# A change to a kernel

A Trainium2 kernel in raw Bass. Each change is traced through the code before it is run; then its result is given, and at the end why.

## The inputs

From the reference program:

~~~python
D_MODEL = 1024
BATCH = 1
SEQ = 512
DEPTH = 2
GRID_W = 64
CTX_LEN = 256
N_MIXERS = 2
BLK = 128
WINDOW = 128
ROPE_BASE = 10000.0
EPS = 1e-6
NEG_INF = -1e30
A_HEADS = 16
A_KV_HEADS = 4
A_GROUP = A_HEADS // A_KV_HEADS
A_HEAD_DIM = 64
A_WIDTH = A_HEADS * A_HEAD_DIM
A_KV_WIDTH = A_KV_HEADS * A_HEAD_DIM
A_IN = A_WIDTH + 2 * A_KV_WIDTH + A_WIDTH
B_HEADS = 16
B_NOPE = 64
B_ROPE = 32
B_V = 64
B_Q_RANK = 256
B_KV_RANK = 128
B_WIDTH = B_HEADS * B_V
B_IN = B_Q_RANK + B_KV_RANK + B_ROPE + B_WIDTH
CHUNK = 64
HEAD_DIM = 64
ROPE_THETA = 10000.0
A_Q_HEADS = (D_MODEL // 2) // HEAD_DIM
A_KV_HEADS_2 = A_Q_HEADS // 4
A_WINDOW = 128
A_PREV_CHUNKS = A_WINDOW // CHUNK
B_KEY_DIM = 128
B_VAL_DIM = 128
B_HEADS_2 = (D_MODEL // 2) // B_VAL_DIM
B_BLOCK = 32
C_HEADS = D_MODEL // HEAD_DIM
C_PREV_CHUNKS = 8
REL_CLIP = 128
D_FF = 2816
CONV_WIDTH = 3
A_Q_DIM = A_Q_HEADS * HEAD_DIM
A_KV_DIM = A_KV_HEADS_2 * HEAD_DIM
B_QK_DIM = B_HEADS_2 * B_KEY_DIM
ODD_IN = 3 * C_DIM
def setup_inputs(seed=0):
    out = dict(first_inputs(seed))
    for name, value in second_inputs(seed + 1).items():
        if name != "x":
            out[name + "_2"] = value
    return out
def setup_inputs(seed=0):
    import zlib
    import numpy as np
    out = dict(_drawn_inputs(seed))
    spreads = {}
    factors = {'norm_g_0': 4.621,
     'a_sinks_0': 8.0,
     'norm_g_1': 7.003,
     'b_q_norm_1': 8.0,
     'b_kv_norm_1': 4.59,
     'even_sinks_2': 8.0,
     'hgrn_norm_w_2': 3.477,
     'ffn_conv_b_2': 3.54}
    for name, (base, spread) in spreads.items():
        noise = np.random.default_rng([zlib.crc32(name.encode()), seed]).standard_normal(out[name].shape)
        drawn = base * np.exp(spread * noise) if base else spread * noise
        out[name] = __import__('jax').numpy.asarray(drawn.astype(out[name].dtype))
    for name, factor in factors.items():
        out[name] = (out[name] * factor).astype(out[name].dtype)
    return out
~~~

## The kernel

This version passes the check below. Parts that the changes do not touch are left out, as marked.

~~~python
from contextlib import ExitStack
import numpy as np
import concourse.bass as bass
from concourse import mybir
F32 = mybir.dt.float32
BF16 = mybir.dt.bfloat16
F32R = mybir.dt.float32r
U8 = mybir.dt.uint8
U32 = mybir.dt.uint32
ALU = mybir.AluOpType
ACT = mybir.ActivationFunctionType
AX_X = mybir.AxisListType.X
# ... lines 13 to 44 left out
    def mark(self, *key):
        self.n += 1
        self.values[(self.name, key)] = self.n
        return self.sem, 1
# ... lines 49 to 53 left out
def build(nc, d, out, band_dram, values, final):
    ctx = ExitStack()
    with ctx:
        def sb(name, shape, dt=F32):
            return ctx.enter_context(nc.sbuf_tensor(name, shape, dt))
        def signal(name):
            return Signal(ctx.enter_context(nc.semaphore(name)), name, values, final)
        ps = ctx.enter_context(nc.psum_tensor("ps", [P, 8, 512], F32))
# ... lines 62 to 69 left out
        SQR = AR + 18688
# ... lines 71 to 82 left out
        BC = over("BC", SQR, 512)[:, :]
        OT = over("OT", SQR + 512, 512)[:, :]
        TMP = over("TMP", SQR, 4 * 512)[:, :].rearrange("p (a b) -> p a b", b=512)
        VR = over("VR", SQR, 4 * P)[:, :].rearrange("p (t c) -> p t c", c=P)
        HM = over("HM", SQR + 512, P)
        MROW = over("MROW", SQR + 3 * 512, 256)
        maskf = over("maskf", SQR + 1024, 512)[:, :]
        def arena_r(name, offset, n, width=S):
            return over(name, AR + offset, n * width, F32R)[:, :].rearrange("p (k r) -> p k r", r=width)
        a_oh, a_ol = arena_r("a_oh", 0, 8, R), arena_r("a_ol", 10752, 8, R)
        e_oh = [arena_r("e_oh0", 0, 4), arena_r("e_oh1", 7680, 4)]
        e_ol = [arena_r("e_ol0", 9728, 4), arena_r("e_ol1", 11776, 4)]
        o_oh, o_ol = arena_r("o_oh", 0, 8), arena_r("o_ol", 4096, 8)
        PK = KC * R + 6 * S
        a_kh = over("a_kh", PK, 4 * R, F32R)[:, :].rearrange("p (j r) -> p j r", r=R)
        a_kl = arena_r("a_kl", 6144, 4, R)
        a_q2 = [arena_r("a_q2_0", 16896, 2, R),
                over("a_q2_1", SQR, 2 * R, F32R)[:, :].rearrange("p (h r) -> p h r", r=R)]
        e_kh = over("e_kh", PK, 2 * S, F32R)[:, :].rearrange("p (j r) -> p j r", r=S)
        e_kl = arena_r("e_kl", 2048, 2)
        e_q2 = [over(f"e_q2_{i}", PK + (2 + 2 * i) * S, 2 * S, F32R)[:, :].rearrange("p (h r) -> p h r", r=S)
# ... lines 104 to 110 stand in the diff
        raww = sb("raww", [P, RAW, SLOT])
        WH = sb("WH", [P, SPLIT, SLOT], F32R)
        with nc.sbuf_tensor("PT2", [P, 6 * S], F32) as t:
            PT = [PT0, PT1, t[:, :].rearrange("p (b q) -> p b q", q=S)]
        WL = sb("WL", [P, SPLIT, SLOT], F32R)
        COL = sb("COL", [P, 4 * P])
        ROPE = sb("ROPE", [P, 2, 512])
        ident = sb("ident", [P, P])
        rotm = sb("rotm", [P, 2, P])
        ones = sb("ones", [P, P])
        oned = sb("oned", [P, 8])
        flip = sb("flip", [P, P], F32R)
        identb = sb("identb", [P, P], BF16)
        maskb = sb("maskb", [P, 512], BF16)
        hmask = sb("hmask", [P, P], U8)
        scan_mask = sb("scan_mask", [P, S])
        SIL = sb("SIL", [P, KC, 32])
        sel8 = sb("sel8", [P, 8])
        MODS = sb("MODS", [P, 2, 24, 2])
# ... lines 130 to 145 left out
        names = """grouped stat_made rinv_made split_hi split_lo statted vec_turned x_turned
            act_out dve_out pool_out squared rms_made diag_made h_made x_made
            scores_made turned pv_made max_made exp_made sink_made rcp_made
            pt_dve pt_act o_made spread_made bc_made gated summed act_step dve_step pool_step const_made""".split()
        sg = {n: signal(n) for n in names}
        (grouped, stat_made, rinv_made, split_hi, split_lo, statted, vec_turned, x_turned, act_out, dve_out,
         pool_out, squared, rms_made, diag_made, h_made, x_made, scores_made, turned,
         pv_made, max_made, exp_made, sink_made, rcp_made, pt_dve, pt_act, o_made,
         spread_made, bc_made, gated, summed,
# ... lines 155 to 161 left out
        band_in = [ctx.enter_context(nc.semaphore(f"band_in{i}")) for i in range(2)]
# ... lines 163 to 255 left out
        def claim(pe, b, *next_readers):
            for sgn, key in readers[b]:
                pe.wait_ge(*sgn[key])
            readers[b] = list(next_readers)
            return ps[:, b, :]
# ... lines 261 to 292 left out
        def summed_stat(pe, st, nt):
            claim(pe, 7, (rms_made, (st,)))
# ... lines 295 to 318 left out
        def norm_stat(pe, st, k, nk, nt, which):
            if k == 0:
                claim(pe, 7, (rms_made, (st,)))
# ... lines 322 to 326 left out
        def square_group(pe, st, g):
            if g == 0:
                claim(pe, lin_bank(("ss", st)), (act_out, ("ss", st)))
# ... lines 330 to 334 left out
        def late_stat(pe, st):
            claim(pe, 7, (rms_made, (st,)))
# ... lines 337 to 361 left out
        def late_low(dve, st, k, w):
            dve.wait_ge(*act_out["hh", st, k])
            nc.vector.scalar_tensor_tensor(HL[:, k, 0:S], XC[:, k, 0:S], col("norm_w_2", 8 * w + k),
                                           HH[:, k, 0:S].bitcast(F32), ALU.mult, ALU.subtract)\
                .then_inc(*h_made.mark(st, k))
        def late_recip(dve, st):
            dve.wait_ge(*rms_made[st])
            nc.vector.tensor_tensor(STAT[:, 2, 0:4], STAT[:, 0, 0:4], STAT[:, 0, 0:4], ALU.mult)\
# ... lines 370 to 375 left out
        def norm_recip(dve, st, nt):
            if st in ("s03", "s13"):
                dve.wait_ge(*statted[st, 7])
                nc.vector.scalar_tensor_tensor(STAT[:, 3, 0:nt], STAT[:, 2, 0:nt], EPS, ps[:, 7, 0:nt], ALU.mult, ALU.add)\
# ... lines 380 to 382 left out
        def norm_spread(pe, st, nt, *next_readers):
            pe.wait_ge(*diag_made[st])
            for a, n in [(0, min(nt, 4))] + ([(4, nt - 4)] if nt > 4 else []):
                b = lin_bank(("rinv", st, a))
                claim(pe, b, *next_readers)
# ... lines 388 to 394 left out
            tl = A["jobs"][r]["tiles"][i]
            n = 2 * (A["at"](r, i) % 2)
            return ps[:, n:n + 2, :].rearrange("p a b -> p (a b)")[:, tl["off"]:tl["off"] + tl["n"] * P]
        def att_scores(pe, A, r, i):
            job = A["jobs"][r]
            t = A["at"](r, i)
            n = 2 * (t % 2)
            for b in (n, n + 1):
                claim(pe, b, (exp_made, (A["name"], r, i)))
# ... lines 404 to 406 left out
            for c0, w, lhs, rhs in job["tiles"][i]["parts"]:
                c0 += job["tiles"][i]["off"]
# ... lines 409 to 413 left out
            ins.then_inc(*scores_made.mark(A["name"], r, i))
        def att_max(dve, A, r, i):
            job = A["jobs"][r]
            t = A["at"](r, i)
            nb = NB[:, r % 4, i:i + 1]
            dve.wait_ge(*scores_made[A["name"], r, i])
            if job["sink"] is None:
# ... lines 421 to 424 left out
            nc.vector.tensor_scalar(nb, MX[:, t % 4:t % 4 + 1], -A["scale"],
                                    NSINK[:, job["sink"]:job["sink"] + 1], ALU.mult, ALU.min)\
                .then_inc(*max_made.mark(A["name"], r, i))
        def att_exp(act, A, r, i):
            job = A["jobs"][r]
# ... lines 430 to 434 left out
            nc.scalar.activation(PB[:, t % 4, 0:job["tiles"][i]["n"] * P], score_span(A, r, i), ACT.Exp,
                                 bias=NB[:, r % 4, i:i + 1], scale=A["scale"], accum_out=SUM[:, r % 4, i:i + 1])\
                .then_inc(*exp_made.mark(A["name"], r, i))
            if job["sink"] is not None and i == job["nq"] - 1:
                nc.scalar.activation(ESK[:, r % 4, 0:i + 1], NB[:, r % 4, 0:i + 1], ACT.Exp,
                                     bias=SINK[:, job["sink"]:job["sink"] + 1])\
# ... lines 441 to 450 left out
        def att_spread(pe, A, r):
            key = ("bc", A["name"], r)
            b = t_bank(key)
            claim(pe, b, (bc_made, (A["name"], r)))
# ... lines 455 to 462 left out
        def att_spread_keep(act, A, r):
            act.wait_ge(*spread_made[A["name"], r])
            if r >= 2:
                act.wait_ge(*A["bc_free"](r - 2))
            w = A["jobs"][r]["nq"] * P
            nc.scalar.activation(A["bc"][:, 0:w], bank(("bc", A["name"], r))[:, 0:w], ACT.Copy)\
                .then_inc(*bc_made.mark(A["name"], r))
        def att_turn(pe, A, r, i):
            t = A["at"](r, i)
            pe.wait_ge(*exp_made[A["name"], r, i])
            for g, (first, blks, eng) in enumerate(A["jobs"][r]["tiles"][i]["lots"]):
                key = (A["name"], r, i, g)
                b = t_bank(("t",) + key)
                claim(pe, b, (pt_dve if eng == "dve" else pt_act, key))
                for q in range(len(blks)):
                    ins = nc.tensor.transpose(ps[:, b, q * P:(q + 1) * P],
                                              PB[:, t % 4, (first + q) * P:(first + q + 1) * P], ident[:, :])
                ins.then_inc(*turned.mark(*key))
        def att_keep(eng_name, A, r, i):
            for g, (first, blks, eng) in enumerate(A["jobs"][r]["tiles"][i]["lots"]):
                if eng != eng_name:
                    continue
                key = (A["name"], r, i, g)
                e = nc.vector if eng == "dve" else nc.scalar
                e.wait_ge(*turned[key])
                if A["pt_free"](r) > 0:
                    e.wait_ge(*pv_made[A["name"], A["pt_free"](r)])
                n, q0 = A["pt"](r)
                dst = PT[n][:, blks[0]:blks[0] + len(blks), q0 + i * P:q0 + (i + 1) * P]
                src = bank(("t",) + key)[:, 0:len(blks) * P].rearrange("p (b q) -> p b q", q=P)
                if eng == "dve":
                    nc.vector.tensor_copy(dst, src).then_inc(*pt_dve.mark(*key))
                else:
                    nc.scalar.activation(dst, src, ACT.Copy).then_inc(*pt_act.mark(*key))
        def att_pv(pe, A, r, q0, q1):
            n = len(A["jobs"][r]["pv"])
            if q0 == 0:
                claim(pe, 7, (o_made, (A["name"], A["jobs"][r]["pair"])))
                for h in (r - 1, r):
                    for i in range(A["jobs"][h]["nq"]):
                        for g, (first, blks, eng) in enumerate(A["jobs"][h]["tiles"][i]["lots"]):
                            pe.wait_ge(*(pt_dve if eng == "dve" else pt_act)[A["name"], h, i, g])
            for q in range(q0, q1):
                for h in (r - 1, r):
                    blk, a, z, v = A["jobs"][h]["pv"][q]
                    p0 = HD * (h % 2)
                    at, q0_ = A["pt"](h)
                    ins = nc.tensor.matmul(ps[p0:p0 + HD, 7, a:z], v, PT[at][:, blk, q0_ + a:q0_ + z], start=(q == 0),
                                           stop=(q == n - 1), skip_group_check=True)
            if q1 == n:
                ins.then_inc(*pv_made.mark(A["name"], r))
        def att_pe(pe, A):
            for t in range(A["steps"]):
                r, i = att_at(A, t)
                if r is not None:
                    att_scores(pe, A, r, i)
                q, j = att_at(A, t - 2)
                if q is not None:
                    att_turn(pe, A, q, j)
                if r is not None and "prep_pe" in A and r + 1 < len(A["jobs"]):
# ... lines 523 to 559 left out
        def att_pool(pool, A):
            for t in range(A["steps"]):
                if t in A["spread_at"]:
                    q = A["spread_at"][t]
                    g = A["gate"](A["jobs"][q])
                    pool.wait_ge(*bc_made[A["name"], q])
                    nc.gpsimd.tensor_tensor(g, g, A["bc"][:, 0:g.shape[-1]], ALU.mult)\
                        .then_inc(*gated.mark(A["name"], q))
        def pair_q_high(act, A, m, hh):
            p0, q2 = HD * hh, A["q2"][m % 2]
            if m >= 2:
                n = A["per"] * (m - 1) - 1
                act.wait_ge(*scores_made[A["name"], n, A["jobs"][n]["nq"] - 1])
            nc.scalar.activation(q2[p0:p0 + HD, hh, :], A["q"][p0:p0 + HD, m, :], ACT.Copy)\
                .then_inc(*act_out.mark("q2", A["name"], m, hh))
        def pair_q_low(dve, A, m, hh):
            p0, q2 = HD * hh, A["q2"][m % 2]
            dve.wait_ge(*act_out["q2", A["name"], m, hh])
            nc.vector.tensor_tensor(q2[HD - p0:2 * HD - p0, hh, :], A["q"][p0:p0 + HD, m, :],
                                    q2[p0:p0 + HD, hh, :].bitcast(F32), ALU.subtract)\
# ... lines 580 to 582 left out
        def pair_k_low(dve, A, j):
            dve.wait_ge(*act_out["kh", A["name"], j])
            nc.vector.tensor_tensor(A["kl"][:, j, :], A["k"][:, j, :], A["kh"][:, j, :].bitcast(F32), ALU.subtract)\
# ... lines 586 to 613 left out
        def finish_att(A):
# ... lines 615 to 618 left out
            A["seq"] = [(r, i) for r, job in enumerate(jobs) for i in range(job["nq"])]
# ... lines 620 to 638 left out
        def rope_products(dve, key, src, cos, sin, n, swap, made=act_out):
# ... lines 640 to 642 left out
            nc.vector.tensor_tensor(TMP[0:kp, 3, 0:n], src, cos, ALU.mult).then_inc(*dve_out.mark("cosed", *key))
            dve.wait_ge(*dve_out[("swapped",) + key])
            nc.vector.tensor_tensor(TMP[0:kp, 2, 0:n], TMP[0:kp, 2, 0:n], sin, ALU.mult)\
# ... lines 646 to 679 left out
        o_band = part(12288, 1024).rearrange("p (b n) -> p b n", n=512)
# ... lines 681 to 687 left out
        LAT = [("lat", 0, S)]
        BOTH = [("lat", 0, S), ("ctx", S, C)]
        def tile(n, parts, lots, off=0):
            return {"n": n, "parts": parts, "lots": lots, "off": off}
        def a_jobs():
            jobs = []
            for m in range(8):
                for seg in ("lat", "ctx"):
                    for hh in range(2):
# ... lines 697 to 700 left out
                        if seg == "lat":
# ... lines 702 to 720 left out
                        jobs.append({"nq": len(tiles), "tiles": tiles, "pv": pv, "sink": 2 * m + hh, "p0": p0,
                                     "pair": (m, seg)})
            return jobs
        def two_parts(dve, hi, lo, src, done):
            chain(dve, dve_step, nc.vector.tensor_copy(hi, src))
            nc.vector.tensor_tensor(lo, src, hi.bitcast(F32), ALU.subtract).then_inc(*o_made.mark(*done))
        def a_gate(job):
            m, seg = job["pair"]
            return a_g[:, m, 0:S] if seg == "lat" else a_g[:, m, S:R]
        def a_keep(dve, job, r):
            m, seg = job["pair"]
            r0, nr = (0, S) if seg == "lat" else (S, C)
            g = a_gate(job)
            dve.wait_ge(*gated["A", r])
            chain(dve, dve_step, nc.vector.tensor_tensor(g, ps[:, 7, 0:nr], g, ALU.mult))
            two_parts(dve, a_oh[:, m, r0:r0 + nr], a_ol[:, m, r0:r0 + nr], g, ("A", (m, seg)))
        fill_at = {int(2.6 * f): f for f in range(len(fillers) + 1)}
        def a_fill_pe(pe, t):
# ... lines 739 to 741 left out
            if r and r % KC == 0:
                l, g, _ = fillers[r - KC]
                b = t_bank(("mods", l, g))
                claim(pe, b, (dve_out, ("mod", l, g)))
# ... lines 746 to 750 left out
            if r < len(fillers):
                key = ("ada",) + fillers[r]
                b = t_bank(key)
                claim(pe, b, (dve_out, ("mrow", r)))
# ... lines 755 to 786 left out
        ATT_A = pair_prep(finish_att({"name": "A", "jobs": a_jobs(), "scale": HD ** -0.5, "keep_o": a_keep,
# ... lines 788 to 791 left out
                                      "bc": BCA, "bc_free": lambda r: gated["A", r],
                                      "q": a_q, "k": a_k, "q2": a_q2, "kh": a_kh, "kl": a_kl}))
        def b_jobs():
            jobs = []
            for m in range(16):
# ... lines 797 to 804 left out
                jobs.append({"nq": NT, "tiles": tiles, "pv": pv, "sink": None, "p0": p0, "pair": (m // 2, "lat")})
            return jobs
        def b_gate(job):
            return b_g[:, job["pair"][0], :]
        def b_keep(dve, job, r):
            g = b_gate(job)
            dve.wait_ge(*gated["B", r])
            nc.vector.tensor_tensor(g, ps[:, 7, :], g, ALU.mult).then_inc(*o_made.mark("B", job["pair"]))
        def b_prep_pe(pe, m, i):
            if i == 0:
                b = t_bank(("bq", m))
                claim(pe, b, (act_out, ("raw", "bq", m)))
# ... lines 817 to 820 left out
            elif i < 3:
                a, n = ((0, S), (S, C))[i - 1]
                b = t_bank(("bk", m, a))
                claim(pe, b, (act_out, ("bk", m, a)))
                nc.tensor.matmul(ps[0:HD, b, 0:n], b_ukv[:, m * P:m * P + HD], b_ckv[:, a:a + n],
                                 start=True, stop=True).then_inc(*grouped.mark("bk", m, a))
        def b_prep_act(act, m, i):
# ... lines 828 to 833 left out
            elif i < 3:
                a, n = ((0, S), (S, C))[i - 1]
                act.wait_ge(*grouped["bk", m, a])
                if m >= 2:
                    act.wait_ge(*scores_made["B", m - 2, 3])
                nc.scalar.activation(b_k[0:HD, m % 2, a:a + n], bank(("bk", m, a))[0:HD, 0:n], ACT.Copy)\
                    .then_inc(*act_out.mark("bk", m, a))
        def b_prep_dve(dve, m, i):
            if i == 1:
                rope_products(dve, ("bq", m), b_raw[0:96, m % 2, :], ROPE[0:96, 0, :], ROPE[0:96, 1, :], S, swap8)
            elif i == 2:
                if m >= 2:
                    dve.wait_ge(*scores_made["B", m - 2, 3])
# ... lines 847 to 851 left out
        ATT_B = finish_att({"name": "B", "jobs": b_jobs(), "scale": 1.0, "keep_o": b_keep, "gate": b_gate,
                            "bc": BC, "bc_free": lambda r: gated["B", r],
                            "prep_pe": b_prep_pe, "prep_act": b_prep_act, "prep_dve": b_prep_dve,
                            "score_wait": b_wait})
        def e_jobs():
            jobs = []
            for m in range(4):
                for hh in range(2):
# ... lines 860 to 874 left out
                    jobs.append({"nq": NT, "tiles": tiles, "pv": pv, "sink": 16 + 2 * m + hh, "p0": p0,
                                 "pair": (m, "lat")})
            return jobs
        def scaled_parts(dve, name, job, r, hi, lo):
            dve.wait_ge(*bc_made[name, r])
            chain(dve, dve_step, nc.vector.tensor_tensor(OT, ps[:, 7, :], BC, ALU.mult))
            two_parts(dve, hi, lo, OT, (name, job["pair"]))
        def e_keep(dve, job, r):
            m = job["pair"][0]
            scaled_parts(dve, "E", job, r, e_oh[0][:, m, :], e_ol[0][:, m, :])
        ATT_E = pair_prep(finish_att({"name": "E", "jobs": e_jobs(), "scale": HD ** -0.5, "keep_o": e_keep,
                                      "per": 2, "bc": BC, "bc_free": lambda r: o_made["E", (r // 2, "lat")], "q": e_q, "k": e_k, "q2": e_q2, "kh": e_kh, "kl": e_kl}))
        def o_jobs():
            jobs = []
            for m in range(16):
                p0 = HD * (m % 2)
                tiles = []
                for i in range(NT):
                    w = (i + 1) * P
                    parts = [(0, w, o_q2[:, m % 2, i * P:(i + 1) * P], k[:, m % 2, 0:w]) for k in (o_kh, o_kl)]
                    parts += [(0, w, flip[:, :], b[:, m % 2, 512 - w:512]) for b in (o_bh, o_bl)]
                    tiles.append(tile(i + 1, parts, [(0, list(range(i + 1)), ("dve", "act")[i % 2])]))
                pv = [(b, b * P, S, o_v[:, b, m * HD:(m + 1) * HD]) for b in range(NT)]
                jobs.append({"nq": NT, "tiles": tiles, "pv": pv, "sink": None, "p0": p0, "pair": (m // 2, "lat")})
# ... lines 899 to 905 stand in the diff
            if i == 0:
                if m >= 2:
                    act.wait_ge(*scores_made["O", m - 2, 3])
                nc.scalar.activation(o_q2[p0:p0 + HD, m % 2, :], o_q[p0:p0 + HD, m // 2, :], ACT.Copy)
                ins = nc.scalar.activation(o_kh[p0:p0 + HD, m % 2, :], o_k[p0:p0 + HD, m // 2, :], ACT.Copy)
                ins.then_inc(*act_out.mark("oh", m))
            elif i == 1:
                nc.scalar.activation(o_kh[o0:o0 + HD, m % 2, :], o_k[p0:p0 + HD, m // 2, :], ACT.Copy)\
                    .then_inc(*act_out.mark("oh2", m))
        def o_prep_dve(dve, m, i):
            p0 = HD * (m % 2)
            o0 = HD - p0
            if i == 1:
                dve.wait_ge(*act_out["oh", m])
                nc.vector.tensor_tensor(o_q2[o0:o0 + HD, m % 2, :], o_q[p0:p0 + HD, m // 2, :],
                                        o_q2[p0:p0 + HD, m % 2, :].bitcast(F32), ALU.subtract)
            if 0 < i < 3:
                at = (p0, o0)[i - 1]
                ins = nc.vector.tensor_tensor(o_kl[at:at + HD, m % 2, :], o_k[p0:p0 + HD, m // 2, :],
                                              o_kh[p0:p0 + HD, m % 2, :].bitcast(F32), ALU.subtract)
                if i == 2:
                    ins.then_inc(*dve_out.mark("ol", m))
        def o_wait(pe, r, i):
            if i == 0:
                pe.wait_ge(*pool_out["band low", r])
# ... lines 931 to 937 stand in the diff
        mrow0 = ARENA[:, 10240:10240 + 512]
        def sync_program(sp):
            for t in range(6):
                src = d["x"][0, t * P:(t + 1) * P, :] if t < 4 else d["ctx"][0, (t - 4) * P:(t - 3) * P, :]
                sp.dma_start(ARENA[:, t * D:(t + 1) * D], src).then_inc(rows_in, 16)
            sp.wait_ge(consts_in, 16 * values.get("nconst", 1))
            for k in range(8):
                sp.dma_start(ada0(k), d["ada_w_0"][k * P:(k + 1) * P, 0:2 * D]).then_inc(ada_in[k // 2], 16)
            for n, (key, src, kc, w, _) in enumerate(panels):
                if n >= RAW:
                    last = panels[n - RAW]
                    if last[4]:
                        sp.wait_ge(*split_lo[last[0],])
                    else:
                        sp.wait_ge(*grouped[values.get(("last use", last[0]), ())])
                sp.dma_start(raw_slot(key), src).then_inc(landed[n % RAW], 16)
            sp.wait_ge(*act_out["out", 3])
            sp.wait_ge(*dve_out["out", 3])
            for t in range(NT):
                sp.dma_start(out[0, t * P:(t + 1) * P, :], OUTB[:, t * D:(t + 1) * D]).then_inc(stored, 16)
            sp.wait_ge(stored, 16 * NT)
        def gpsimd_program(pool):
# ... lines 960 to 970 left out
            nc.gpsimd.tensor_copy(ext[:, 0:384], ext[:, 384:385].to_broadcast([16, 384]))\
                .then_inc(*pool_out.mark("ext"))
            pool.wait_ge(*pool_out["ext"])
# ... lines 974 to 981 left out
                sum_squares(pool, "n1", m, R)
            pool.wait_ge(*x_made["ao", 7, "ctx"])
            pool.dma_start(b_ukv, d["b_w_ukv_1"]).then_inc(heads_in, 16)
            pool.dma_start(b_uq, d["b_w_uq_1"].rearrange("(k p) n -> p k n", p=P)).then_inc(heads_in, 16)
            split_low(pool, ("b_g", 7))
            att_pool(pool, ATT_B)
            pool.wait_ge(*dve_out["roped", "bq", 15])
            pool.dma_start(ROPE[:, :, :], d["k_rope_e"]).then_inc(rope_in[2], 16)
            for m in range(8):
                sum_squares(pool, "nf", m, S)
            split_low(pool, ("e_gb", 3))
            pool.wait_ge(*o_made["E", (3, "lat")])
            for m in range(8):
                split_low(pool, split_keys[split_at["e_o", m] + 2])
                sum_squares(pool, "s01", m, S)
            split_low(pool, ("down", 0, 2, 0))
            for m in range(8):
                split_low(pool, split_keys[split_at["down", 0, 2, m] + 2])
                sum_squares(pool, "s03", m, S)
# ... lines 1001 to 1018 stand in the diff
            split_low(pool, ("down", 1, 2, 0))
            for m in range(8):
                split_low(pool, split_keys[min(split_at["down", 1, 2, m] + 2, len(split_keys) - 1)])
                sum_squares(pool, "s13", m, S)
        low_done = [0]
        def split_low(pool, key):
            while low_done[0] <= split_at[key]:
                k = split_keys[low_done[0]]
                hi, lo = parts_of(k)
                pool.wait_ge(*split_hi[k,])
                landed_wait(pool, k)
                nc.gpsimd.tensor_tensor(lo, raw_slot(k), hi.bitcast(F32), ALU.subtract).then_inc(*split_lo.mark(k))
                low_done[0] += 1
        def band_row(m):
            return bass.AP(band_dram.tensor, band_dram.offset + m * 768 + 1, [[1, P], [1, 512]])
        def tensor_program(pe):
            pe.wait_ge(consts_in, 16 * values.get("nconst", 1))
            pe.wait_ge(*const_made["o3"])
            pe.wait_ge(*dve_out["vr_zero"])
            claim(pe, 7, (dve_out, ("cols",)))
# ... lines 1039 to 1043 left out
            for t in range(6):
                for hf in range(2):
                    b = lin_bank(("xt", t, hf))
                    claim(pe, b, (act_out if hf else dve_out, ("xt", t, hf)))
# ... lines 1048 to 1053 left out
            claim(pe, lin_bank("ada0"), (act_out, ("mrow0",)))
            for k in range(8):
# ... lines 1056 to 1062 left out
                if k == 0:
                    norm_stats(pe, "n0", 8, 6, 0)
                    norm_spread(pe, "n0", 6, (dve_out, ("scaled", "n0", 7)))
            claim(pe, 7, (dve_out, ("modcols",)))
# ... lines 1067 to 1073 left out
            norm_spread(pe, "n1", 6, (dve_out, ("scaled", "n1", 7)))
# ... lines 1075 to 1086 left out
            for t in range(NT):
                for hf in range(2):
                    b = lin_bank(("out", t, hf))
                    claim(pe, b, (act_out if hf else dve_out, ("out", t)))
# ... lines 1091 to 1097 left out
        def lin(pe, stage, key, m, h_, segs, *reader_of, ready=None, split=True):
# ... lines 1099 to 1104 left out
            for name, r0, nr in segs:
                gk = (stage, m, name)
                b = lin_bank(gk)
                claim(pe, b, *[f(m, name) for f in reader_of])
# ... lines 1109 to 1124 left out
        def lin_pair(pe, two, h_, segs, ready, st=None):
            outs = []
            for stage, key, m, reader_of in two:
                pe.wait_ge(*split_lo[key,])
                for name, r0, nr in segs:
                    b = lin_bank((stage, m, name))
                    claim(pe, b, reader_of(m, name))
# ... lines 1132 to 1144 left out
        def lin_rows(pe, stage, name, c, nn, tiles, reader):
            for t in tiles:
                claim(pe, lin_bank((stage, t)), reader(t))
# ... lines 1148 to 1163 left out
        def mixer_a_pe(pe):
            lin_pair(pe, [("ak", ("a_k", m), m,
                           lambda m, s: (act_out, ("raw", "ak", m)) if s == "lat" else (act_out, ("akc", m)))
                          for m in range(2)], h_at, BOTH, lambda k: h_made["n0", k])
            lin_rows(pe, "av", "a_v", 0, 256, range(6), lambda t: (act_out, ("av", t)))
            for m in range(8):
                lin(pe, "aq", ("a_q", m), m, h_at, BOTH,
                    lambda m, s: (act_out, ("raw", "aq", m)) if s == "lat" else (act_out, ("aqc", m)))
# ... lines 1172 to 1176 left out
            for m in range(8):
                lin(pe, "ao", ("a_o", m), m, lambda r0, nr: lambda k: (a_oh[:, k, r0:r0 + nr], a_ol[:, k, r0:r0 + nr]),
                    BOTH, lambda m, s: (x_made, ("ao", m, s)), ready=(lambda k: o_made["A", (k, "ctx")]) if m == 0 else None)
        def mixer_b_pe(pe):
# ... lines 1181 to 1197 left out
            for t in range(6):
                for hf in range(2):
                    b = lin_bank(("bv", t, hf))
                    claim(pe, b, (act_out if hf else dve_out, ("bv", t, hf)))
# ... lines 1202 to 1211 left out
            for m in range(8):
                lin(pe, "bo", ("b_o", m), m, lambda r0, nr: lambda k: b_g[:, k, r0:r0 + nr], LAT,
                    lambda m, s: (x_made, ("bo", m)), split=False,
                    ready=(lambda k: o_made["B", (k, "lat")]) if m == 0 else None)
        def even_pe(pe):
# ... lines 1217 to 1240 left out
            out_lin(pe, "eo", "e_o", mixed, "s01", lambda k: o_made["E", (k, "lat")] if k < 4 else o_made["hg", k - 4])
# ... lines 1242 to 1251 left out
        def hgrn_pe(pe):
            for n in range(4):
                b = lin_bank(("ket", n))
                claim(pe, b, (act_out, ("ket", n)))
# ... lines 1256 to 1260 left out
                claim(pe, b, (dve_out, ("gs", n)))
# ... lines 1262 to 1271 left out
                for q in range(4):
                    claim(pe, lin_bank(("gd", n, q)), (dve_out, ("st", n, 3)))
# ... lines 1274 to 1285 left out
                claim(pe, 7, (dve_out, ("go", n)))
# ... lines 1287 to 1300 left out
        def ffn_pe(pe, l):
            before, after = ("s02", "s03") if l == 0 else ("s12", "s13")
            for what, i in ffn_order():
# ... lines 1304 to 1317 left out
                for m in range(8):
# ... lines 1319 to 1322 left out
                    claim(pe, b, (dve_out, ("part", l, i, m)))
# ... lines 1324 to 1326 left out
                        j = (c0 + k) % 10
                        ins = split_product(ps[:, b, :], lambda k: (wh[:, k, :], wl[:, k, :]),
                                            lambda k: (f_h[:, j, :], f_l[:, j, :]), [k], k == 0, k == n - 1)
                    ins.then_inc(*grouped.mark(*gk))
                    last_use(key, *gk)
        def odd_pe(pe):
            lin_pair(pe, [("ok", ("o_k", m), m, lambda m, s: (dve_out, ("ok", m))) for m in range(2)], h_at, LAT,
                     lambda k: h_made["s10", k], "s10")
            for m in range(2, 8):
                lin(pe, "ok", ("o_k", m), m, h_at, LAT, lambda m, s: (dve_out, ("ok", m)))
                if m == 2:
                    late_stat(pe, "s10")
                if m == 3:
                    late_spread(pe, "s10")
            for i in range(4):
                lin_rows(pe, f"ov{i}", "o_v", i, 256, range(4), lambda t: (dve_out, (f"ov{i}", t)))
            for m in range(8):
                lin(pe, "oq", ("o_q", m), m, h_at, LAT, lambda m, s: (dve_out, ("oq", m)))
            pe.wait_ge(*dve_out["oq", 7])
            pe.wait_ge(*dve_out["ov3", 3])
            att_pe(pe, ATT_O)
            out_lin(pe, "oo", "o_o", lambda r0, nr: lambda k: (o_oh[:, k, r0:r0 + nr], o_ol[:, k, r0:r0 + nr]), "s11",
                    lambda k: o_made["O", (k, "lat")])
        def copy_out(act, dst, key, done, func=ACT.Copy, scale=1.0, src=None):
            act.wait_ge(*grouped[key])
            nc.scalar.activation(dst, src if src is not None else bank(key)[:, 0:dst.shape[-1]], func, scale=scale)\
                .then_inc(*act_out.mark(*done))
        def scalar_program(act):
            nconst = [0]
            def load(dst, src):
                nconst[0] += 1
                act.dma_start(dst, src).then_inc(consts_in, 16)
            load(ident[:, :], d["k_ident"])
            for t, vs in enumerate(VEC_TILES):
                at = 0
                for name, k in vs:
                    src = d[name]
                    load(VR[at:at + k, t, :], src)
                    at += k
            load(rotm[:, :, :], d["k_rot"])
            load(sel8[:, :], d["k_sel8"])
            load(maskf, d["k_mask"])
            load(HM[:, :], d["k_hmask"])
            load(scan_mask[:, :], d["k_scan"])
            load(SINK[:, 0:16], d["a_sinks_0"].partition_broadcast(P))
# ... lines 1372 to 1393 left out
            for m in range(2):
                copy_out(act, raw[m % 2], ("ak", m, "lat"), ("raw", "ak", m))
# ... lines 1396 to 1406 left out
            for m in range(8):
                act.wait_ge(*dve_out["roped", "aq", m - 2] if m >= 2 else dve_out["roped", "ak", m])
                copy_out(act, raw[m % 2], ("aq", m, "lat"), ("raw", "aq", m))
                copy_out(act, a_q[:, m, S:R], ("aq", m, "ctx"), ("aqc", m))
                ahead(act, ("a_q", m), 3)
            for m in range(8):
                copy_out(act, a_g[:, m, 0:S], ("ag", m, "lat"), ("ag", m, "lat"), ACT.Silu)
# ... lines 1414 to 1431 left out
            act.wait_ge(*grouped["kr", 0, "lat"])
            nc.scalar.activation(raw[0][96:P, :], bank(("kr", 0, "lat"))[96:P, :], ACT.Copy)\
                .then_inc(*act_out.mark("kr", "lat"))
# ... lines 1435 to 1439 left out
            for m in range(2):
                copy_out(act, b_cq[:, m, :], ("cq", m, "lat"), ("cq", m))
# ... lines 1442 to 1448 left out
            for m in range(8):
                copy_out(act, b_g[:, m, :], ("bg", m, "lat"), ("bg", m), ACT.Silu)
# ... lines 1451 to 1510 left out
            act.wait_ge(*pv_made["O", 15])
# ... lines 1512 to 1528 left out
        def high_parts(act, st, shift=None, l=None):
            for k in range(8):
                act.wait_ge(*dve_out["scaled", st, k])
# ... lines 1532 to 1559 left out
        def ffn_act(act, l):
# ... lines 1561 to 1568 left out
            def high(m):
# ... lines 1570 to 1573 left out
            for what, i in ffn_order():
                if what == "up":
                    ahead(act, ("up_u", l, i), 3)
                    gelu(i)
                    high(i)
# ... lines 1579 to 1585 left out
        def vector_program(dve):
# ... lines 1587 to 1600 left out
            nc.vector.tensor_scalar(NSINK[:, :], SINK[:, :], -1.0, None, ALU.mult).then_inc(*dve_out.mark("nsink"))
# ... lines 1602 to 1604 left out
            nc.vector.tensor_tensor(LB[:, 1, :], l0, LB[:, 0, :], ALU.subtract)
            nc.vector.tensor_tensor(LB[:, 2, :], l1, LB[:, 0, :], ALU.subtract).then_inc(*dve_out.mark("lbd"))
# ... lines 1607 to 1635 left out
            dve.wait_ge(*act_out["kr", "lat"])
            chain(dve, dve_step, nc.vector.stream_shuffle(TMP[96:P, 2, :], raw[0][96:P, :], swap8))
            nc.vector.tensor_tensor(TMP[96:P, 2, :], TMP[96:P, 2, :], ROPE[96:P, 1, :], ALU.mult)
            chain(dve, dve_step, nc.vector.tensor_tensor(TMP[96:P, 3, :], raw[0][96:P, :], ROPE[96:P, 0, :], ALU.mult))
# ... lines 1640 to 1643 left out
            for a, n in ((0, S), (S, C)):
                dve.wait_ge(*rinv_made["nkv", a // P])
                ins = nc.vector.scalar_tensor_tensor(b_ckv[:, a:a + n], b_ckv[:, a:a + n], col("b_kv_norm_1", 0),
                                                     bank(("rinv", "nkv", a // P))[:, 0:n], ALU.mult, ALU.mult)
# ... lines 1648 to 1651 left out
            for k in range(2):
                nc.vector.scalar_tensor_tensor(b_cq[:, k, :], b_cq[:, k, :], col("b_q_norm_1", k),
                                               bank(("rinv", "nq", 0)), ALU.mult, ALU.mult)\
# ... lines 1655 to 1664 left out
            for k in range(9):
                if k < 8:
                    nc.vector.scalar_tensor_tensor(XC[:, k, 0:S], XC[:, k, 0:S], col("final_g", k),
                                                   bank(("rinv", "nf", 0)), ALU.mult, ALU.mult)\
# ... lines 1669 to 1673 left out
            keep_y(dve, "s01", lambda m: ("eo", m, "lat"))
# ... lines 1675 to 1677 left out
            for m in range(8):
                late_scaled(dve, o_k[:, m, :], ("ok", m, "lat"), ("ok", m), "s10")
            for i in range(4):
                for t in range(4):
                    dve.wait_ge(*grouped[f"ov{i}", t])
                    nc.vector.tensor_scalar(o_v[:, t, i * 256:(i + 1) * 256], bank((f"ov{i}", t))[:, 0:256],
                                            STAT[:, 1, t:t + 1], None, ALU.mult)\
                        .then_inc(*dve_out.mark(f"ov{i}", t))
            for m in range(8):
                late_scaled(dve, o_q[:, m, :], ("oq", m, "lat"), ("oq", m), "s10", HD ** -0.5)
# ... lines 1688 to 1691 left out
            keep_y(dve, "s11", lambda m: ("oo", m, "lat"))
# ... lines 1693 to 1699 left out
        def residual(dve, st, segs, l):
            for m in range(8):
                for j, (s, r0, nr) in enumerate(segs):
                    dve.wait_ge(*grouped[st, m, s])
                    nc.vector.scalar_tensor_tensor(XC[:, m, r0:r0 + nr], bank((st, m, s))[:, 0:nr],
                                                   MODS[:, l, 16 + m, j:j + 1], XC[:, m, r0:r0 + nr], ALU.mult, ALU.add)\
                        .then_inc(*(x_made.mark(st, m, s) if len(segs) == 2 else x_made.mark(st, m)))
        def gains(dve, l):
            chain(dve, dve_step, nc.vector.tensor_scalar(GS[:, :, :], MODS[:, l, 8:16, :], 1.0, None, ALU.add))
            for j in range(2):
                ins = nc.vector.tensor_tensor(GS[:, :, j], GS[:, :, j],
                                              COL[:, VCOL[f"norm_g_{l}"]:VCOL[f"norm_g_{l}"] + 8], ALU.mult)
            ins.then_inc(*dve_out.mark("modb", l))
            dve.wait_ge(*dve_out["modb", l])
        def normed_parts(dve, st, l=None, w=None):
            dve.wait_ge(*rinv_made[st, 0 if l is None else 4])
            segs = LAT if l is None else BOTH
            for k in range(9):
                if k < 8:
                    if k >= 2:
                        dve.wait_ge(*h_made[st, k - 2])
                    for j, (s, r0, nr) in enumerate(segs):
                        gain = col("norm_w_2", 8 * w + k) if l is None else GS[:, k, j:j + 1]
                        ins = nc.vector.scalar_tensor_tensor(SQ[:, k % 2, r0:r0 + nr], XC[:, k, r0:r0 + nr], gain,
                                                             bank(("rinv", st, 4 * j))[:, 0:nr], ALU.mult, ALU.mult)
                    ins.then_inc(*dve_out.mark("scaled", st, k))
                if k >= 1:
                    q = k - 1
                    dve.wait_ge(*act_out["hh", st, q])
                    for j, (s, r0, nr) in enumerate(segs):
                        t, hi, lo = (b[:, i, r0:r0 + nr] for b, i in ((SQ, q % 2), (HH, q), (HL, q)))
                        if l is None:
                            ins = nc.vector.tensor_tensor(lo, t, hi.bitcast(F32), ALU.subtract)
                        else:
                            ins = nc.vector.scalar_tensor_tensor(lo, t, MODS[:, l, q, j:j + 1], hi.bitcast(F32),
                                                                 ALU.add, ALU.subtract)
# ... lines 1736 to 1740 left out
        def add_y(dve, st, w):
            dve.wait_ge(*rinv_made[st, 0])
            for k in range(9):
                if k < 8:
                    nc.vector.scalar_tensor_tensor(y_of[st][:, k, :], y_of[st][:, k, :], col("norm_w_2", 8 * w + k),
                                                   bank(("rinv", st, 0)), ALU.mult, ALU.mult)\
# ... lines 1747 to 1751 left out
        def post_norm(dve, st, w, nxt):
            norm_recip(dve, st, 4)
            dve.wait_ge(*rinv_made[st, 0])
            for k in range(10):
                if k < 8:
                    nc.vector.scalar_tensor_tensor(y_of[st][:, k, :], y_of[st][:, k, :], col("norm_w_2", 8 * w + k),
                                                   bank(("rinv", st, 0)), ALU.mult, ALU.mult)\
# ... lines 1759 to 1766 left out
        def late_scaled(dve, dst, key, done, st, by=None):
            dve.wait_ge(*grouped[key])
            dve.wait_ge(*act_out["r2", st])
            if by is None:
                ins = nc.vector.tensor_tensor(dst, bank(key), R2B, ALU.mult)
            else:
                ins = nc.vector.scalar_tensor_tensor(dst, bank(key), by, R2B, ALU.mult, ALU.mult)
            ins.then_inc(*dve_out.mark(*done))
        def even_dve(dve):
            dve.wait_ge(rope_in[2], 16)
            for m in range(4):
                late_scaled(dve, e_f[:, m, :], ("ef", m, "lat"), ("efr", m), "s00")
            late_scaled(dve, raw[0], ("ek", 0, "lat"), ("raw", "ek", 0), "s00")
# ... lines 1780 to 1782 left out
            for m in range(4):
                late_scaled(dve, raw[(m + 1) % 2], ("eq", m, "lat"), ("raw", "eq", m), "s00")
# ... lines 1785 to 1789 left out
            chain(dve, dve_step, nc.vector.tensor_tensor(LB[:, 4, :], LB[:, 1, :], LB[:, 3, :], ALU.mult))
            chain(dve, dve_step, nc.vector.tensor_scalar(LB[:, 5, :], LB[:, 4, :], -1.0, 1.0, ALU.mult, ALU.add))
            for n in range(4):
                dve.wait_ge(*act_out["ef", n])
                nc.vector.tensor_scalar(e_f[:, n, :], e_f[:, n, :], LB[:, 5, n:n + 1], LB[:, 4, n:n + 1],
                                        ALU.mult, ALU.add).then_inc(*dve_out.mark("f0", n))
                dve.wait_ge(*dve_out["f0", n])
                nc.vector.tensor_scalar(e_kk[:, n, :], e_f[:, n, :], -1.0, 1.0, ALU.mult, ALU.add)\
                    .then_inc(*dve_out.mark("f", n))
            for n in range(4):
                dve.wait_ge(*act_out["lf", n])
                nc.vector.tensor_tensor_scan(e_cum[:, n, :], scan_mask[:, :], e_f[:, n, :], 0.0, ALU.mult, ALU.add)\
# ... lines 1802 to 1804 left out
                nc.vector.tensor_tensor(e_f[:, n, :].rearrange("p (b l) -> p b l", l=32),
                                        cum[:, :, 31:32].to_broadcast([P, 16, 32]), cum, ALU.subtract)\
                    .then_inc(*dve_out.mark("lc", n))
            for n in range(4):
# ... lines 1809 to 1811 left out
                chain(dve, dve_step, nc.vector.tensor_tensor(e_qb[:, n, :], e_qb[:, n, :], R2B, ALU.mult))
                dve.wait_ge(*grouped["eqb", n, "lat"])
                nc.vector.tensor_tensor(e_qb[:, n, :], bank(("eqb", n, "lat")), e_qb[:, n, :], ALU.mult)\
                    .then_inc(*dve_out.mark("qd", n))
                dve.wait_ge(*act_out["elc", n])
                nc.vector.tensor_tensor(e_kd[:, n, :], e_kd[:, n, :], e_kk[:, n, :], ALU.mult)\
                    .then_inc(*dve_out.mark("kd", n))
                nc.vector.tensor_tensor(e_f[:, n, :], e_f[:, n, :], e_kk[:, n, :], ALU.mult)\
                    .then_inc(*dve_out.mark("ke", n))
            for m in range(4):
                late_scaled(dve, e_gb[:, m, :], ("egb", m, "lat"), ("egbr", m), "s00")
# ... lines 1823 to 1826 left out
        def hgrn_dve(dve):
            dve.wait_ge(*o_made["E", (3, "lat")])
# ... lines 1829 to 1852 left out
        def hgrn_gated(dve, n):
            dve.wait_ge(*rinv_made[f"g{n}", 0])
            nc.vector.scalar_tensor_tensor(g_rec, g_o, col("hgrn_norm_w_2", n), bank(("rinv", f"g{n}", 0)),
                                           ALU.mult, ALU.mult).then_inc(*dve_out.mark("hg_n", n))
            dve.wait_ge(*dve_out["hg_n", n])
            chain(dve, dve_step, nc.vector.tensor_tensor(g_rec, g_rec, e_gb[:, n, :], ALU.mult))
            two_parts(dve, e_oh[1][:, n, :], e_ol[1][:, n, :], g_rec, ("hg", n))
        def states(dve, n, t):
            dve.wait_ge(*grouped["gd", n])
            for b4 in range(4):
# ... lines 1863 to 1867 left out
                ins = nc.vector.scalar_tensor_tensor(g_st[:, b + 1, :], g_st[:, b, :], blk_decay[:, n, b:b + 1],
                                                     bank(("gd", n, b4))[:, t * P:(t + 1) * P], ALU.mult, ALU.add)
# ... lines 1870 to 1874 left out
        def ffn_dve(dve, l):
            cw, cb = f"conv_w{l}", "ffn_conv_b_2"
            y = y_of["s03" if l == 0 else "s13"]
            def conv(m):
                u, c = f_u[:, m % 2, :], f_c[:, m % 2, :]
                late_scaled(dve, u, (f"u{l}", m, "lat"), ("u", l, m), "s02" if l == 0 else "s12")
# ... lines 1881 to 1883 left out
                chain(dve, dve_step, nc.vector.tensor_scalar(c, u, col(cw, 44 + m), col(cb, 22 * l + m),
                                                             ALU.mult, ALU.add))
                chain(dve, dve_step, nc.vector.scalar_tensor_tensor(c[:, 1:S], u[:, 0:S - 1], col(cw, 22 + m),
                                                                    c[:, 1:S], ALU.mult, ALU.add))
                nc.vector.scalar_tensor_tensor(c[:, 2:S], u[:, 0:S - 2], col(cw, m), c[:, 2:S],
                                               ALU.mult, ALU.add).then_inc(*dve_out.mark("conv", l, m))
            def gate(m):
                dve.wait_ge(*act_out["gelu", l, m])
                dve.wait_ge(*grouped[f"v{l}", m, "lat"])
                nc.vector.tensor_tensor(f_e[:, m % 2, :], bank((f"v{l}", m, "lat")), f_e[:, m % 2, :],
                                        ALU.mult).then_inc(*dve_out.mark("prod", l, m))
            def low(m):
                dve.wait_ge(*act_out["fh", l, m])
                nc.vector.tensor_tensor(f_l[:, m % 10, :], f_e[:, m % 2, :], f_h[:, m % 10, :].bitcast(F32),
                                        ALU.subtract).then_inc(*dve_out.mark("fa", l, m))
            for what, i in ffn_order():
                if what == "up":
                    conv(i)
                    gate(i)
                    low(i)
# ... lines 1904 to 2006 left out
~~~

## The check

Each version is built for the chip and then run in the instruction-level simulator with its race detector on. The run must end, and the outputs must be finite and agree with the reference within bounds. A version can fail by a data race, a semaphore race, a deadlock, NaN or inf, wrong values, a read of memory that it has not written, or a refusal by the build. The simulator fills memory that was never written with NaN and refuses most reads of bytes that still belong to an earlier tile.

## Change 1, to the kernel above

~~~diff
--- before.py
+++ after.py
@@ -104,7 +104,7 @@
                 for i in range(2)]
         o_kh, o_kl, o_q2 = [over(f"o_{n}", PK + 2 * i * S, 2 * S, F32R)[:, :].rearrange("p (b r) -> p b r", r=S)
                             for i, n in enumerate(("kh", "kl", "q2"))]
-        o_bh, o_bl = arena_r("o_bh", 13312, 2), arena_r("o_bl", 12288, 2)
+        o_bh, o_bl = arena_r("o_bh", 13312, 2), arena_r("o_bl", 14336, 2)
         f_h, f_l = arena_r("f_h", 0, 10), arena_r("f_l", 5120, 10)
         ctx.enter_context(nc.sbuf_tensor("regions", [P, max(overlays)], F32))
         XC = sb("XC", [P, KC, R])
@@ -899,7 +899,21 @@
             return jobs
         def o_keep(dve, job, r):
             m = job["pair"][0]
-            scaled_parts(dve, "O", job, r, o_oh[:, m, :], o_ol[:, m, :])
+            if m == 7:
+                dve.wait_ge(*o_made["O", (m - 1, "lat")])
+                scaled_parts(dve, "O", job, r, o_oh[:, m, :], o_ol[:, m, :])
+                return
+            dve.wait_ge(*bc_made["O", r])
+            if m:
+                dve.wait_ge(*o_made["O", (m - 1, "lat")])
+            nc.vector.tensor_tensor(OT[:, :], ps[:, 7, :], BC[:, :], ALU.mult).then_inc(*dve_out.mark("o scaled", m))
+        def o_parts_pool(pool, m):
+            pool.wait_ge(*dve_out["o scaled", m])
+            nc.gpsimd.tensor_copy(o_oh[:, m, :], OT[:, :]).then_inc(*pool_out.mark("o high", m))
+            pool.wait_ge(*pool_out["o high", m])
+            nc.gpsimd.tensor_tensor(o_ol[:, m, :], OT[:, :], o_oh[:, m, :].bitcast(F32), ALU.subtract)\
+                .then_inc(*o_made.mark("O", (m, "lat")))
+            pool.wait_ge(*o_made["O", (m, "lat")])
         def o_prep_act(act, m, i):
             p0 = HD * (m % 2)
             o0 = HD - p0
@@ -931,7 +945,7 @@
                 pe.wait_ge(*act_out["oh2", r])
                 pe.wait_ge(*dve_out["ol", r])
         ATT_O = finish_att({"name": "O", "jobs": o_jobs(), "scale": 1.0, "keep_o": o_keep, "score_wait": o_wait,
-                            "bc": BC, "bc_free": lambda r: o_made["O", (r // 2, "lat")],
+                            "bc": BC, "bc_free": lambda r: dve_out["o scaled", r // 2],
                             "prep_act": o_prep_act, "prep_dve": o_prep_dve})
         def ada0(k):
             return ADA[:, k * 2 * D:(k + 1) * 2 * D] if k < 6 else part(6144 + (k - 6) * 2 * D, 2 * D)
@@ -1001,18 +1015,23 @@
             pool.wait_ge(ext_in, 32)
             split_low(pool, ("o_q", 7))
             pool.wait_ge(*split_lo[("o_q", 7),])
+            pool.dma_start(o_band[:, 0, :], band_row(0)).then_inc(band_in[0], 16)
             for m in range(16):
-                if m >= 2:
-                    pool.wait_ge(*scores_made["O", m - 2, 3])
-                pool.dma_start(o_band[:, m % 2, :], band_row(m)).then_inc(band_in[m % 2], 16)
+                if m + 1 < 16:
+                    pool.dma_start(o_band[:, (m + 1) % 2, :], band_row(m + 1)).then_inc(band_in[(m + 1) % 2], 16)
                 pool.wait_ge(band_in[m % 2], 16 * (m // 2 + 1))
                 nc.gpsimd.memset(o_band[64:P, m % 2, 448:512], NEG).then_inc(*pool_out.mark("band", m))
                 pool.wait_ge(*pool_out["band", m])
+                if m >= 5 and m % 2:
+                    o_parts_pool(pool, (m - 5) // 2)
+                if m >= 2:
+                    pool.wait_ge(*scores_made["O", m - 2, 3])
                 nc.gpsimd.tensor_copy(o_bh[:, m % 2, :], o_band[:, m % 2, :]).then_inc(*pool_out.mark("band high", m))
                 pool.wait_ge(*pool_out["band high", m])
                 nc.gpsimd.tensor_tensor(o_bl[:, m % 2, :], o_band[:, m % 2, :], o_bh[:, m % 2, :].bitcast(F32),
                                         ALU.subtract).then_inc(*pool_out.mark("band low", m))
                 pool.wait_ge(*pool_out["band low", m])
+            o_parts_pool(pool, 6)
             for m in range(8):
                 split_low(pool, split_keys[split_at["o_o", m] + 2])
                 sum_squares(pool, "s11", m, S)
~~~

### Trace

1. The hunks, in order.
 - `o_bl` moves from arena column 12288 to 14336 (2 x 512 columns, F32R).
 - `o_keep`: for m = 0..6 the DVE only writes `OT` and marks `dve_out["o scaled", m]`. For m = 7 it waits on `o_made["O", (6, "lat")]` and runs the old `scaled_parts`.
 - New `o_parts_pool`: Pool writes `o_oh[:, m]`, marks `pool_out["o high", m]`, writes `o_ol[:, m]` and marks `o_made["O", (m, "lat")]`.
 - `bc_free` for O becomes `dve_out["o scaled", r // 2]`.
 - Pool band loop: the DMA of `o_band` runs one trip ahead, the wait on `scores_made[m - 2, 3]` moves behind the memset, and `o_parts_pool` is called at odd m from 5 on. Pair 6 follows the loop.

2. `o_bl` placement. `o_band = part(12288, 1024)` covers the same 1024 columns that `o_bl` used to cover, if `part` counts arena columns as the names suggest, so the old subtraction ran in place. The new set is `o_band` 12288..13311, `o_bh` 13312..14335, `o_bl` 14336..15359. The arena reaches at least 18432 (`a_q2_0` at 16896 plus 2 x 768), and `SQR` sits at `AR + 18688`, so there is no out-of-bounds access. Whether another odd-stage buffer lies at 14336 depends on lines 646 to 687, which are left out. No clash is shown.

3. Band prefetch. Is slot (m+1)%2 free when the DMA for band m+1 is issued? Its readers are the copy and subtraction of trip m-1, which end in `pool.wait_ge(*pool_out["band low", m])` of that trip. At m = 0 slot 1 has no earlier band. The memset on slot m%2 follows `pool.wait_ge(band_in[m % 2], 16 * (m // 2 + 1))`: m = 0 needs 16 on band_in[0], m = 1 needs 16 on band_in[1], m = 2 needs 32 on band_in[0], m = 15 needs 128 on band_in[1]. Each semaphore has one band DMA in flight: trip m issues for the other parity, and that parity's earlier DMA was waited for in trip m-1. The counts close.

4. `o_bh`/`o_bl` reuse. PE reads slot m%2 in the scores of job m-2. The wait `scores_made["O", m - 2, 3]` still stands before the `tensor_copy` into `o_bh`, and `o_bl` is written after that. The memset now runs before this wait, but it touches `o_band`, which PE does not read once `o_bl` has left it. Closed.

5. `OT` and `BC`. The DVE writes `OT` for pair m after `o_made["O", (m - 1, "lat")]`, meant to follow Pool's last read of `OT`. ACT overwrites `BC` for job r after `dve_out["o scaled", (r - 2) // 2]`. For r = 15 that is key 6, which is marked, and key 7 is never requested. The protection of PSUM bank 7 stays on `o_made`, which is later than the DVE read. The intent is sound, provided that the values behind `o_made` mean what their keys say.

6. Operands on Pool. `o_parts_pool` uses SBUF only: `OT`, `o_oh`, `o_ol`. In `o_keep` the product in PSUM bank 7 is read only by the DVE. Pool's high part is followed by a wait on `pool_out["o high", m]` before it is read back. Legal and ordered.

7. Cycle through program order, taking ideal semaphore values. Pool's trip 2k+5 waits for "o scaled" k. It has passed trip 2k+4, so band low 2k+4 exists, and no band wait holds PE through job 2k+4. Turns of job 2k+1 come at step 4(2k+1)+3+2 = 8k+9, and scores of job 2k+5 start at step 8k+20. The exact step of the pv lies in omitted lines, so the distance looks sufficient but is not proven. For k = 1..6 the new wait of pair k on pair k-1 is met at trip 2k+3, which needs "o scaled" k-1 and scores through job 2k. No cycle appears by this route.

8. Semaphore numbering. The printed class has:
 `self.n += 1`
 `self.values[(self.name, key)] = self.n`
 `return self.sem, 1`
 A key's value is its rank in the order in which marks are traced, and the increment is always 1. That rank equals the runtime count only if the increments occur in trace order. Signals with two producers are split by engine in this file, as in `pt_dve` and `pt_act`. Who marks `o_made`? The DVE does in `two_parts` (A, E, hg, O) and in `b_keep`. After the change Pool does too, for O pairs 0..6. Both use the one object `o_made`, hence one `n`.

9. The required runtime order is A (16 marks: 8 pairs times lat and ctx), B (8), E (4), hg (4), O 0..6 on Pool, O 7 on the DVE. `vector_program` traces A through hg and then O 7. `gpsimd_program` traces O 0..6. They are separate functions, each tracing its whole engine stream, so the seven Pool marks cannot fall between hg 3 and O 7. Which program is traced first is not printed, so both orders are followed.

10. Pool traced first. O 0..6 get values 1..7, `("A", (0, "lat"))` gets 8, and `("A", (0, "ctx"))` gets 9. At run time the first A pair raises the semaphore to 1. `att_pv` for the second A pair does `claim(pe, 7, (o_made, (A["name"], A["jobs"][r]["pair"])))`, and `claim` waits for the previous reader, `("A", (0, "lat"))`, at 8. Pool's O increments lie far behind it: Pool itself waits on `x_made["ao", 7, "ctx"]`, which needs all of A. The DVE's next `a_keep` needs that pv. PE, DVE and Pool stay blocked.

11. Vector traced first. A takes 1..16, B 17..24, E 25..28, hg 29..32, O 7 takes 33, then O 0..6 take 34..40. At run time the semaphore stands at 32 when O 0 is made, and Pool's increment makes 33. Pool then runs `pool.wait_ge(*o_made["O", (m, "lat")])` with 34. The only further increment is Pool's next one or the DVE's O 7. The DVE is held at pair 1 by its wait for O 0 at 34. Pool waits for ever here too.

12. Could a two-pass `values` table repair this? It supplies numbers for keys used before they are traced, but the printed `mark` still assigns the trace rank. Lines 13 to 44 are left out, yet the increment of 1 and the rank are both printed. The suspicion stands.

13. Weighing. Apart from the open placement of `o_bl`, band buffers, `OT`, `BC`, bank 7 and engine legality close on printed lines. The shared `o_made` counter does not: under either trace order a wait asks for more increments than can arrive. The increments fall short of the target, so waits are not met early before the stall. The forecast is a hang, in mixer A's attention or at the first Pool output part.

Verdict before the run: it deadlocks (chance of passing: 5 in 100).

### Result

The version deadlocked.

~~~text
DeadlockException: Deadlock detected!
simulate(): machine quiescent with 7 timeline(s) still parked — deadlock:
  Core 0: PL waits for DVE, DVE waits for PE, PE waits for PL.
  Core 0: PL is stuck at I-20666 (EventSemaphore, just before kernel.py:1029): o_made (Sem125) is 33 and must be >= 34. DVE I-19489 (TensorTensor, kernel.py:726) would add 1, but comes 142 instructions after I-19248, where DVE is stuck; 6 more instructions would add to it.
  Core 0: DVE is stuck at I-19248 (TensorReduce, kernel.py:421): scores_made (Sem116) is 211 and must be >= 212. PE I-10128 (Matmult, kernel.py:412) would add 1, but comes 19 instructions after I-10107, where PE is stuck; 44 more instructions would add to it.
  Core 0: PE is stuck at I-10107 (EventSemaphore, just after kernel.py:478): o_made (Sem125) is 33 and must be >= 34. PL I-20687 (TensorTensor, kernel.py:914) would add 1, but comes 12 instructions after I-20666, where PL is stuck; 6 more instructions would add to it.
  Core 0: ACT is stuck at I-15458 (EventSemaphore, just before kernel.py:468): spread_made (Sem126) is 29 and must be >= 30. PE I-10122 (Matmult, kernel.py:459) would add 1, but comes 14 instructions after I-10107, where PE is stuck; 6 more instructions would add to it.
  Core 0: SP is stuck at I-21479 (DMACopy, kernel.py:967): split_lo (Sem104) is 163 and must be >= 164. PL I-20792 (TensorTensor, kernel.py:1049) would add 1, but comes 72 instructions after I-20666, where PL is stuck; 75 more instructions would add to it.
~~~

## Trying a fix

Step 11 found this fault. O pair 0 raises `o_made` to 33; PL at line 1029 and PE at its claim of bank 7 wait for 34. DVE's pair 7 owns rank 33. Pool's parts need a counter that only Pool raises; `pool_out` is one.

~~~diff
--- before.py
+++ after.py
@@ -498,5 +498,6 @@
             n = len(A["jobs"][r]["pv"])
             if q0 == 0:
-                claim(pe, 7, (o_made, (A["name"], A["jobs"][r]["pair"])))
+                pair = A["jobs"][r]["pair"]
+                claim(pe, 7, A["o_read"](pair) if "o_read" in A else (o_made, (A["name"], pair)))
                 for h in (r - 1, r):
                     for i in range(A["jobs"][h]["nq"]):
@@ -901,10 +902,10 @@
             m = job["pair"][0]
             if m == 7:
-                dve.wait_ge(*o_made["O", (m - 1, "lat")])
+                dve.wait_ge(*pool_out["o low", m - 1])
                 scaled_parts(dve, "O", job, r, o_oh[:, m, :], o_ol[:, m, :])
                 return
             dve.wait_ge(*bc_made["O", r])
             if m:
-                dve.wait_ge(*o_made["O", (m - 1, "lat")])
+                dve.wait_ge(*pool_out["o low", m - 1])
             nc.vector.tensor_tensor(OT[:, :], ps[:, 7, :], BC[:, :], ALU.mult).then_inc(*dve_out.mark("o scaled", m))
         def o_parts_pool(pool, m):
@@ -913,6 +914,6 @@
             pool.wait_ge(*pool_out["o high", m])
             nc.gpsimd.tensor_tensor(o_ol[:, m, :], OT[:, :], o_oh[:, m, :].bitcast(F32), ALU.subtract)\
-                .then_inc(*o_made.mark("O", (m, "lat")))
-            pool.wait_ge(*o_made["O", (m, "lat")])
+                .then_inc(*pool_out.mark("o low", m))
+            pool.wait_ge(*pool_out["o low", m])
         def o_prep_act(act, m, i):
             p0 = HD * (m % 2)
@@ -947,4 +948,6 @@
         ATT_O = finish_att({"name": "O", "jobs": o_jobs(), "scale": 1.0, "keep_o": o_keep, "score_wait": o_wait,
                             "bc": BC, "bc_free": lambda r: dve_out["o scaled", r // 2],
+                            "o_read": lambda pair: (dve_out, ("o scaled", pair[0])) if pair[0] < 7
+                            else (o_made, ("O", pair)),
                             "prep_act": o_prep_act, "prep_dve": o_prep_dve})
         def ada0(k):
@@ -1366,5 +1369,5 @@
             att_pe(pe, ATT_O)
             out_lin(pe, "oo", "o_o", lambda r0, nr: lambda k: (o_oh[:, k, r0:r0 + nr], o_ol[:, k, r0:r0 + nr]), "s11",
-                    lambda k: o_made["O", (k, "lat")])
+                    lambda k: pool_out["o low", k] if k < 7 else o_made["O", (k, "lat")])
         def copy_out(act, dst, key, done, func=ACT.Copy, scale=1.0, src=None):
             act.wait_ge(*grouped[key])
~~~

`o_made` is again raised by the DVE alone, so O 7 is its 33rd mark in both orders. Bank 7 is released by the DVE's read of it, and `OT` and the output product follow Pool's "o low". The risks are a left-out line that asks `o_made` for an O pair below 7, another buffer under the moved `o_bl`, and a late cycle in the Pool schedule. None shows in the printed lines, so a pass is likely. Chance of passing: 82 in 100.

The patched version passed the check.

The pass confirms that with `o_made` raised by the DVE alone at the printed places the waits are met. This cures the fault and keeps Pool's parts for pairs 0 to 6, the early band DMA and the moved `o_bl`. Nothing of the change is given up, and the printed lines show no other place to mend. No run tested a hunk alone, so the earlier release of bank 7 is not separately proven, and the patched version was not run on a chip.

## Why change 1 failed

The rule comes from the code: `mark` stores a key's rank in trace order, while each instruction adds only 1 at run time. A wait on a signal with two producing engines therefore holds when every increment ranked up to its value can arrive before the wait is passed, and every higher-ranked one comes after the wait or after all of those. Here the wait for 34 counts O 7 at rank 33, which can only come after that wait. In the kernel before the change, `two_parts` and `b_keep` put the printed marks of `o_made` on the DVE, whose one stream is both traced and run in that order.

A chip would hang too (not run): the wait values and increments are in the program itself.

The trace in hindsight. The forecast was right. Steps 8 and 11 decided it, with their count of 32 marks before O and the counter stopping at 33.

Step 11 also holds a false statement: "The DVE is held at pair 1 by its wait for O 0 at 34". The DVE stands at a TensorReduce that needs `scores_made` at 212. PE is the engine held at 34 beside Pool, and step 11 left out its `claim` of bank 7.

Step 10 followed the trace order that did not occur. The result settles that the vector stream is numbered first.

Step 2 rested on left-out lines 646 to 687, and step 7 on other left-out lines. The patched version keeps that `o_bl` placement and band loop and passes the check.

To carry over. When a change moves some increments of a semaphore to another engine, and wait values are ranks given while each engine's program is traced, number all its marks in trace order and compare them with the run order. Where they differ, follow every waiter on that semaphore, bank claims included, and ask whether an increment it counts can come only after it, or one it does not count can come in place of one it does.
